# A change to a kernel

A Trainium2 kernel in Tile. Each change is traced through the code before it is run; then its result is given, and at the end why.

## The inputs

From the reference program:

~~~python
D_MODEL = 2048
BATCH = 1
SEQ = 256
DEPTH = 2
NORM_EPS = 1e-6
MLSTM_HEADS = 8
MLSTM_DQK = D_MODEL // 16
MLSTM_DV = D_MODEL // 8
MLSTM_CHUNK = 64
SSD_D_INNER = D_MODEL
SSD_HEADDIM = 64
SSD_HEADS = SSD_D_INNER // SSD_HEADDIM
SSD_STATE = 128
SSD_GROUPS = 8
SSD_CONV = 4
SSD_CHUNK = 128
ATTN_HEADS = 16
ATTN_HEAD_DIM = D_MODEL // ATTN_HEADS
MOBA_BLOCK = 256
MOBA_TOPK = 3
MOBA_Q_CHUNK = 16
ROPE_THETA = 10000.0
D_FF = (8 * D_MODEL + 3 * 256 - 1) // (3 * 256) * 256
MLSTM_QK_W = MLSTM_HEADS * MLSTM_DQK
MLSTM_V_W = MLSTM_HEADS * MLSTM_DV
SSD_BC_W = SSD_GROUPS * SSD_STATE
SSD_XBC_W = SSD_D_INNER + 2 * SSD_BC_W
IN_SPLITS = (MLSTM_QK_W, MLSTM_QK_W, MLSTM_V_W, MLSTM_V_W, MLSTM_HEADS, MLSTM_HEADS,
             SSD_D_INNER, SSD_XBC_W, SSD_HEADS)
IN_COLS = sum(IN_SPLITS)
MIX_W = MLSTM_V_W + SSD_D_INNER
kernel_name = 'hybrid_mlstm_ssd_moba_block'
~~~

The reference program's inputs, by name, type and shape:

~~~text
x: float32 [1, 256, 2048]
l0_norm_mix: float32 [2048]
l0_w_in: float32 [2048, 12336]
l0_mlstm_gate_bias: float32 [16]
l0_mlstm_norm: float32 [2048]
l0_ssd_conv_w: float32 [4, 4096]
l0_ssd_conv_b: float32 [4096]
l0_ssd_dt_bias: float32 [32]
l0_ssd_a_log: float32 [32]
l0_ssd_d: float32 [32]
l0_ssd_norm: float32 [2048]
l0_w_out: float32 [4096, 2048]
l0_norm_ffn: float32 [2048]
l0_ffn_gate: float32 [2048, 5632]
l0_ffn_up: float32 [2048, 5632]
l0_ffn_down: float32 [5632, 2048]
l1_norm_mix: float32 [2048]
l1_w_qkv: float32 [2048, 6144]
l1_w_o: float32 [2048, 2048]
l1_norm_ffn: float32 [2048]
l1_ffn_gate: float32 [2048, 5632]
l1_ffn_up: float32 [2048, 5632]
l1_ffn_down: float32 [5632, 2048]
final_norm: float32 [2048]
~~~

## The kernel

This version passes the check below. Parts that the changes do not touch are left out, as marked.

~~~python
from contextlib import ExitStack
import numpy as np
import concourse.bass as bass
import concourse.tile as tile
from concourse import mybir
from concourse._compat import with_exitstack
F32 = mybir.dt.float32
F32R = mybir.dt.float32r
AF = mybir.ActivationFunctionType
OP = mybir.AluOpType
AX = mybir.AxisListType
PSUM = bass.MemoryType.PSUM
DRAM = bass.MemoryType.DRAM
P = 128
T = 256
NT = T // P
D = 2048
KD = D // P
DFF = 5632
STRIP = 512
KC = 2
EPS = 1e-6
NEG = -1e30
MH, MDK, MDV = 8, 128, 256
SH, SHD, SG = 32, 64, 8
AH, AHD = 16, 128
C_Q, C_K, C_V, C_O, C_I, C_F, C_Z, C_X, C_B, C_C, C_DT = (
    0, 1024, 2048, 4096, 6144, 6152, 6160, 8208, 10256, 11280, 12304)
WARM = (8, 8)
SPACE = {"raw": 6, "sum": 2, "wh": 6, "wl": 6, "xa": 8, "sk": 3, "s": 9, "vh": 2}
PLAN = {
    "bc": "PPPPPPPP", "xz": "PPPPPPPP", "qk0": "PPPPPPPP", "w1": ("PSPSPSPP", "PSPSPSPP"),
    "v0": "PPPSPSPP", "o": "PPPSPSPP", "qk1": "PPPSPSPP", "v1": "PPPSPSPP", "w2": ("PPPSPSPP", "PPPSPSPP"),
    "x": "PSPSPSPP", "x0": "PPPSPSPP", "down4": ("PSPSPSPP", "PSPSPSPP"), "down3": ("PSPSPP", "PPPSPP"),
    "av0": "PPPSPSPP", "aq": "PPPSPSPP", "av1": "PPPSPSPP", "wo": ("PPPPPPPP", "PPPSPSPP"),
}
def _host_constants():
    idx = np.arange(P)
    ident = np.eye(P, dtype=np.float32)
    tri = np.where(idx[None, :] >= idx[:, None], 0.0, NEG).astype(np.float32)
    upto = np.ascontiguousarray(tri.T)
    mask_ls = np.concatenate([upto, np.zeros((P, P), np.float32), upto], axis=1)
    half = AHD // 2
    expo = -np.arange(half, dtype=np.float32) / np.float32(half)
    inv = np.power(10000.0, expo.astype(np.float64)).astype(np.float32)
    ang = (np.arange(T, dtype=np.float32)[:, None] * inv[None, :]).astype(np.float64)
    cos, sin = np.cos(ang).astype(np.float32), np.sin(ang).astype(np.float32)
    by_tok = np.stack([cos, -sin, sin], axis=1).reshape(NT, P, 3 * half)
    rope = np.ascontiguousarray(by_tok.transpose(1, 0, 2).reshape(P, NT * 3 * half))
    return {"ident": ident, "mask_sl": tri, "mask_ls": mask_ls, "rope": rope}
@with_exitstack
def hybrid_trunk(ctx: ExitStack, tc: tile.TileContext, a: dict, out: bass.AP):
    nc = tc.nc
    def pool(name, **kw):
        return ctx.enter_context(tc.tile_pool(name=name, bufs=1, **kw))
    pad = pool("pad")
    pad.tile([P, 32], F32, name="pad")
    big = pool("big")
    cst = pool("cst")
    sml = pool("sml")
    tmp = pool("tmp")
    psm = pool("psm", space=PSUM)
    drp = pool("drp", space=DRAM)
    x_in = a["x"][0]
    out2 = out[0]
    def home(tag):
        return lambda shape, name, dt=F32: big.tile(shape, dt, tag=tag, name=name, bufs=SPACE[tag])
    xa_home, sk_home, s_home, vh_home = home("xa"), home("sk"), home("s"), home("vh")
    def t2(shape, name, dt=F32):
        return tmp.tile(shape, dt, tag="tmp", name=name, bufs=9)
    def tiny(shape, tag):
        return sml.tile(shape, F32, tag=tag, name=tag, bufs=2)
    turn = [0]
    AUX = (6, 7, 4, 5)
    def bank(i, name):
        return psm.tile([P, 512], F32, tag=f"b{i}", name=name)
    def aux_bank(name):
        turn[0] += 1
        return bank(AUX[(turn[0] - 1) % len(AUX)], name)
    ones = cst.tile([P, P], F32, name="ones")
    nc.gpsimd.memset(ones, 1.0)
    xin = [big.tile([P, D], F32, tag="xr", name=f"xin{t}", bufs=2) for t in range(NT)]
    def load_x(lo, n):
        for t in range(NT):
            nc.sync.dma_start(xin[t][:, lo:lo + n], x_in[t * P:(t + 1) * P, lo:lo + n])
    load_x(0, T)
    rows = cst.tile([P, P], F32, name="rows")
    by_row = lambda nm: a[nm].rearrange("(a b) -> a b", b=P)
    nc.scalar.dma_start(rows[:16, :], by_row("l0_norm_mix"))
    def warm_up(n):
        b = aux_bank("warm")
        for _ in range(n):
            ins = nc.tensor.matmul(b[:, :P], ones, ones, start=True, stop=True).ins
        return ins
    ident = cst.tile([P, P], F32, name="ident")
    nc.scalar.dma_start(ident, a["ident"])
    pv = cst.tile([P, P], F32, name="pv")
    pr = aux_bank("p_rows")
    with tc.issue_after(warm_up(WARM[0])):
        rows_turned = nc.tensor.transpose(pr[:, :16], rows[:16, :], ident[:16, :16]).ins
    nc.vector.tensor_copy(pv[:, :16], pr[:, :16])
    G_MIX0, G_FFN0, G_MIX1, G_FFN1, G_ML, G_SS, G_CB = 0, 16, 32, 48, 64, 80, 96
    square = cst.tile([P, 1], F32, name="square")
    nc.scalar.activation(square, ones[:, :1], AF.Square)
    mhalf = cst.tile([P, 16], F32, name="mhalf")
    nc.gpsimd.memset(mhalf, -0.5)
    def rsqrt_mean(dst, src, n):
        m = tiny([P, 16], "rs")
        w = src.shape[-1]
        nc.vector.tensor_scalar(m[:, :w], src, 1.0 / n, EPS, op0=OP.mult, op1=OP.add)
        nc.gpsimd.tensor_tensor(dst, m[:, :w], mhalf[:, :w], op=OP.pow)
    def split(h, l, src, gain=None):
        if gain is None:
            nc.scalar.copy(h, src)
            nc.vector.tensor_sub(l, src, h.bitcast(F32))
        else:
            fresh[0] = nc.scalar.activation(h, src, AF.Copy, scale=gain).ins
            fresh[1] = nc.vector.scalar_tensor_tensor(l, src, gain, h.bitcast(F32), op0=OP.mult, op1=OP.subtract).ins
    last, cast, nth, fresh = [None], [None], [None], [None, None]
    clock = [0]
    held = [False]
    pending = []
    def later(wait, name, fn, *args):
        pending.append((clock[0] + wait, len(pending), name, fn, args))
    def run_until(keep):
        while pending:
            nxt = min(pending, key=lambda p: p[:2])
            if keep(nxt):
                break
            pending.remove(nxt)
            nxt[3](*nxt[4])
    def tick():
        clock[0] += 1
        run_until(lambda p: held[0] or p[0] > clock[0])
    def need(name):
        if any(q[2] == name for q in pending):
            assert not held[0], name
            run_until(lambda p: not any(q[2] == name for q in pending))
    class KT:
        def __init__(self, name, n, home, sums=None):
            self.name, self.pairs, self.home = name, [None] * (n // 2), home
            self.sums, self.sum_home = {}, sums or {}
        def pair(self, j):
            if self.pairs[j] is None:
                self.pairs[j] = self.home([P, 2, 2, T], f"{self.name}{j}", F32R)
            return self.pairs[j]
        def parts(self, k):
            need((self.name, k // 2))
            b = self.pair(k // 2)
            return b[:, k % 2, 0, :], b[:, k % 2, 1, :]
        def summed(self, j):
            need((self.name, j))
            if j not in self.sums:
                b = self.pair(j)
                xg = t2([P, 2, T], "xg")
                nc.vector.tensor_add(xg, b[:, :, 0, :].bitcast(F32), b[:, :, 1, :].bitcast(F32))
                self.sums[j] = activation_sums(xg, self.sum_home[j])
            return self.sums[j]
    def transpose_split(kt, j, src, gcol):
        b = kt.pair(j)
        pt = aux_bank("p_tr")
        for i in range(2):
            for t in range(NT):
                turned = nc.tensor.transpose(pt[:, i * T + t * P:i * T + (t + 1) * P], src[t][:, i * P:(i + 1) * P], ident)
        pair = pt.rearrange("p (a b) -> p a b", a=2)
        gains = None if gcol is None else [pv[:, gcol + 2 * j + i:gcol + 2 * j + i + 1] for i in range(2)]
        if j in kt.sums:
            xg = t2([P, 2, T], "xg")
            if gains is None:
                nc.scalar.copy(xg, pair)
            else:
                for i in range(2):
                    nc.scalar.activation(xg[:, i, :], pair[:, i, :], AF.Copy, scale=gains[i])
            split(b[:, :, 0, :], b[:, :, 1, :], xg)
            kt.sums[j] = activation_sums(xg, kt.sum_home[j])
        elif gains is None:
            split(b[:, :, 0, :], b[:, :, 1, :], pair)
        else:
            for i in range(2):
                split(b[:, i, 0, :], b[:, i, 1, :], pair[:, i, :], gains[i])
        return turned.ins
    def activation_sums(a, home):
        a11, a12, a21, a22 = a[:, 1, :P], a[:, 0, :P], a[:, 1, P:], a[:, 0, P:]
        sf = t2([P, 4, P], "sf")
        nc.vector.tensor_add(sf[:, 0, :], a21, a22)
        nc.vector.tensor_sub(sf[:, 2, :], a11, a21)
        nc.vector.tensor_sub(sf[:, 1, :], sf[:, 0, :], a11)
        nc.vector.tensor_sub(sf[:, 3, :], a12, sf[:, 1, :])
        sk = home([P, 4, 2, P], "sk", F32R)
        split(sk[:, :, 0, :], sk[:, :, 1, :], sf)
        return sk
    def turn_strip(kt, s, src, gcol, wait, step=0):
        for i in range(2):
            later(wait + i * step, (kt.name, 2 * s + i), transpose_split, kt, 2 * s + i,
                  [x[:, i * T:(i + 1) * T] for x in src], gcol)
    def weights(src, row, summed):
        raw = []
        for w, col in src:
            raw.append(home("raw")([P, 2, STRIP], "raw"))
            nc.sync.dma_start(raw[-1], w[row:row + 2 * P, col:col + STRIP].rearrange("(a p) f -> p a f", p=P))
        def parts(of, n=2):
            h = home("wh")([P, 2, STRIP], "wh", F32R)
            cast[0] = nc.scalar.copy(h[:, :n, :], of[:, :n, :]).ins
            return of, h, n
        def low(of, h, n):
            l = home("wl")([P, 2, STRIP], "wl", F32R)
            last[0] = nc.vector.tensor_sub(l[:, :n, :], of[:, :n, :], h[:, :n, :].bitcast(F32)).ins
            return [(h[:, i, :], l[:, i, :]) for i in range(n)]
        with tc.high_priority(offset=800), tc.issue_after(last[0]), tc.issue_after(cast[0]):
            if not summed:
                return [low(*parts(r)) for r in raw]
            a, b = raw
            sums = home("sum")([P, 2, STRIP], "sums")
            nc.vector.tensor_sub(sums[:, 0, :], b[:, 1, :], a[:, 1, :])
            pa = parts(a)
            nc.vector.tensor_sub(b[:, 1, :], b[:, 0, :], b[:, 1, :])
            pb = parts(b)
            nc.vector.tensor_sub(sums[:, 1, :], b[:, 0, :], sums[:, 0, :])
            b21, b11 = low(*pa)
            ps = parts(sums)
            nc.vector.tensor_sub(a[:, 0, :], a[:, 0, :], sums[:, 1, :])
            b22, t3 = low(*pb)
            pt = parts(a, 1)
            t1, t2_ = low(*ps)
            t4, = low(*pt)
            return b21, b11, b22, t3, t1, t2_, t4
    def block(src, kt, row, plan, after_sums=None, lead=1, ready=None, order=(0, 2, 1, 3)):
        n = len(plan)
        F = [None] * 4
        pre = None
        E = {}
        def add(dst, a, b, start, stop, **kw):
            (ah, al), (bh, bl) = a, b
            nc.tensor.matmul(dst, ah, bh, start=start, stop=False, **kw)
            nc.tensor.matmul(dst, ah, bl, start=False, stop=False, **kw)
            nth[0] = nc.tensor.matmul(dst, al, bh, start=False, stop=stop, **kw).ins
        first_s, last_s = plan.find("S"), plan.rfind("S")
        turn[0] = 0
        group = []
        for j in range(n):
            if plan[j] == "S":
                sk = kt.summed(j)
                held[0] = True
                b21, b11, b22, t3, t1, t2_, t4 = weights(src, row + 2 * j * P, True)
                tok = lambda k, t: tuple(x[:, t * P:(t + 1) * P] for x in kt.parts(k))
                k2, k1 = 2 * j, 2 * j + 1
                a11, a12, a22 = tok(k1, 0), tok(k2, 0), tok(k2, 1)
# ... lines 248 to 250 left out
                for p in (2, 1, 3, 7, 5, 6, 4):
                    if p in (2, 3, 4):
                        i = p - 2
                        fresh = F[i] is None
                        if fresh:
                            F[i] = bank(i, "acc_f")
                        add(F[i], *prod[p], start=fresh, stop=False)
                    else:
                        if p not in E:
                            E[p] = bank({1: 4, 7: 5, 5: 6, 6: 7}[p], "acc_e")
                        add(E[p], *prod[p], start=j == first_s, stop=j == last_s)
                if j == last_s:
                    pre = [t2([P, STRIP], "pre") for _ in range(4)]
                    p1, v, u3, w = pre
                    with tc.high_priority(offset=1600):
                        nc.scalar.copy(p1, E[1])
                        nc.vector.tensor_add(v, p1, E[6])
                        nc.vector.tensor_add(u3, v, E[7])
                        nc.vector.tensor_add(v, v, E[5])
                        nc.vector.tensor_add(w, u3, E[5])
                    if after_sums is not None:
                        after_sums(pre)
            else:
                group.append((j, weights(src, row + 2 * j * P, False)))
                if ready is not None:
                    ready(j, False)
                if len(group) < lead and j < n - 1 and n - j <= lead:
                    continue
                for i in order:
                    t, s = divmod(i, 2)
                    first = F[i] is None
                    if first:
                        F[i] = bank(i, "acc_f")
                    halves = (slice(0, T), slice(T, STRIP)) if lead > 1 and j == n - 1 and i == order[-1] else (slice(0, STRIP),)
                    for cs in halves:
                        for jj, w in group:
                            for kk in range(2):
                                xh, xl = kt.parts(2 * jj + kk)
                                ts = slice(t * P, (t + 1) * P)
                                add(F[i][:, cs], (xh[:, ts], xl[:, ts]), [v[:, cs] for v in w[s][kk]],
                                    start=first and jj == group[0][0] and kk == 0, stop=jj == n - 1 and kk == 1,
                                    skip_group_check=cs.start > 0)
                    if ready is not None and i == 1:
                        with tc.issue_after(nth[0]):
                            ready(j, True)
                group = []
            tick()
            if j == last_s:
                held[0] = False
        return F, pre
    def gathered(F, pre):
        for i in (0, 2, 1, 3):
            if pre is None:
                yield i // 2, i % 2, F[i]
            else:
                with tc.high_priority(offset=1600):
                    nc.vector.tensor_add(pre[i], pre[i], F[i])
                yield i // 2, i % 2, pre[i]
    def sumsq(acc, src):
        j = t2([P, src.shape[-1]], "sq")
        nc.scalar.activation(j, src, AF.Square, accum_out=acc)
    def norm_of(name, ss4):
        ss = tiny([P, NT], "ss")
        nc.vector.tensor_reduce(ss, ss4, axis=AX.X, op=OP.add)
        r = cst.tile([P, NT], F32, name="r" + name)
        rsqrt_mean(r, ss, D)
        return r
    w_in = a["l0_w_in"]
    xt0 = KT("xa", KD, xa_home, {j: s_home for j in range(KD // 2)})
    ss0 = cst.tile([P, NT, 4], F32, name="ss0")
    first_done = []
    def input_part(j):
        return transpose_split(xt0, j, [xin[t][:, j * T:(j + 1) * T] for t in range(NT)], G_MIX0)
    def input_ready(j, behind_products):
        if behind_products:
            if j < 7:
                with tc.high_priority(offset=1200):
                    input_part(j + 1)
            if j == 1:
                first_done.extend((cast[0], last[0], nth[0]))
        elif j == 0:
            load_x(T, T)
        elif j % 2 and j < 7:
            load_x((j + 1) * T, STRIP)
    def bc_block(s, ready=None):
        return block(((w_in, C_B + s * STRIP), (w_in, C_C + s * STRIP)), xt0, 0, PLAN["bc"], ready=ready)
    cb = {}
    bct = {}
    def conv_pair(dst, src, ch):
        pt = aux_bank("p_cv")
        for i in range(2):
            for t in range(NT):
                nc.tensor.transpose(pt[:, i * T + t * P:i * T + (t + 1) * P], src[t][:, i * P:(i + 1) * P], ident)
        cv = t2([P, 2, T], "cv")
        for i in range(2):
            ct = ch + i
            nc.scalar.activation(cv[:, i, :], pt[:, i * T:(i + 1) * T], AF.Identity, bias=convb[:, ct:ct + 1],
                                 scale=convw[:, 96 + ct:97 + ct])
        for i in range(2):
            ct = ch + i
            for tap in range(3):
                sh = 3 - tap
                nc.vector.scalar_tensor_tensor(cv[:, i, sh:], pt[:, i * T:(i + 1) * T - sh],
                                               convw[:, 32 * tap + ct:32 * tap + ct + 1], cv[:, i, sh:],
                                               op0=OP.mult, op1=OP.add)
        th = t2([P, 2, T], "thc")
        nc.scalar.activation(th, cv, AF.Tanh)
        nc.vector.scalar_tensor_tensor(dst, th, 1.0, cv, op0=OP.add, op1=OP.mult)
    def scaled(t, src, r):
        d = t2([P, STRIP], "tok")
        with tc.high_priority(offset=1600):
            nc.scalar.activation(d, src, AF.Copy, scale=r[:, t:t + 1])
        return d
    def bc_done(s, got):
        tok = {}
        for t, i, src in gathered(*got):
            tok[i, t] = scaled(t, src, r0_)
        for i, nm in enumerate("bc"):
            bct[s, i] = s_home([P, 4, T], f"{nm}T{s}")
            for j in range(2):
                later(1 + i, ("bc", s), conv_pair, bct[s, i][:, 2 * j:2 * j + 2, :],
                      [tok[i, t][:, j * T:(j + 1) * T] for t in range(NT)], 16 + 8 * i + 4 * s + 2 * j)
        for j in range(2):
            later(4 + j, "cb", cb_pair, s, j)
    def cb_pair(s, j):
        need(("bc", s))
        cb[2 * s + j] = s_home([P, 2, W3], "cb")
        for g in range(2):
            bT, cT = bct[s, 0][:, 2 * j + g, :], bct[s, 1][:, 2 * j + g, :]
            pcb = aux_bank("p_cb")
            nc.tensor.matmul(pcb[:, :T], bT[:, :P], cT, start=True, stop=True)
            nc.tensor.matmul(pcb[:, T:W3], bT[:, P:], cT[:, P:], start=True, stop=True)
            nc.scalar.copy(cb[2 * s + j][:, g, :], pcb[:, :W3])
    with tc.high_priority(offset=2000):
        with tc.issue_after(rows_turned):
            turned = input_part(0)
        cast[0], last[0] = fresh
        with tc.issue_after(turned):
            warm_up(WARM[1])
    FB = bc_block(0, input_ready)
    settled = ExitStack()
    for ins in first_done:
        settled.enter_context(tc.issue_after(ins))
    for c in range(4):
        for t in range(NT):
            sumsq(ss0[:, t, c:c + 1], xin[t][:, c * STRIP:(c + 1) * STRIP])
    r0_ = norm_of("0", ss0)
    pb = aux_bank("p_rb")
    for t in range(NT):
        dg = t2([P, P], "dg")
        nc.vector.tensor_scalar(dg, ident, r0_[:, t:t + 1], None, op0=OP.mult)
        nc.tensor.matmul(pb[:, t * P:(t + 1) * P], ones, dg, start=True, stop=True)
    rb0 = cst.tile([P, T], F32, name="rb0")
    nc.scalar.copy(rb0, pb[:, :T])
    rh0 = cst.tile([P, NT], F32, name="rh0")
    nc.vector.tensor_scalar(rh0, r0_, 0.5, None, op0=OP.mult)
    bc_done(0, FB)
    W3 = T + P
    mask_sl = cst.tile([P, P], F32, name="mask_sl")
    nc.gpsimd.dma_start(mask_sl, a["mask_sl"])
    r0 = 16
    for nm, n in (("l0_norm_ffn", 16), ("l1_norm_mix", 16), ("l1_norm_ffn", 16),
                  ("l0_mlstm_norm", 16), ("l0_ssd_norm", 16), ("l0_ssd_conv_b", 32)):
        nc.gpsimd.dma_start(rows[r0:r0 + n, :], by_row(nm))
        r0 += n
    pr = aux_bank("p_rows2")
    nc.tensor.transpose(pr[:, :P], rows, ident)
    nc.vector.tensor_copy(pv[:, 16:], pr[:, 16:P])
    gbias = cst.tile([96, 1], F32, name="gbias")
    alog = cst.tile([64, 1], F32, name="alog")
    nc.gpsimd.memset(gbias, 0.0)
    nc.gpsimd.memset(alog, 0.0)
    col1 = lambda v: v.rearrange("(a b) -> a b", b=1)
    nc.gpsimd.dma_start(gbias[0:8], col1(a["l0_mlstm_gate_bias"][8:16]))
    nc.gpsimd.dma_start(gbias[32:64], col1(a["l0_ssd_dt_bias"]))
    nc.gpsimd.dma_start(gbias[64:72], col1(a["l0_mlstm_gate_bias"][0:8]))
    nc.gpsimd.dma_start(alog[32:64], col1(a["l0_ssd_a_log"]))
    d_bc = cst.tile([P, SH], F32, name="d_bc")
    dsrc = a["l0_ssd_d"]
    nc.gpsimd.dma_start(d_bc, bass.AP(tensor=dsrc.tensor, offset=dsrc.offset, ap=[[0, P], [1, SH]]))
    cw_rows = t2([P, P], "cw_rows")
    nc.gpsimd.dma_start(cw_rows, a["l0_ssd_conv_w"].rearrange("j (c p) -> (j c) p", p=P))
    pcw = aux_bank("p_cw")
    nc.tensor.transpose(pcw[:, :P], cw_rows, ident)
    convw = cst.tile([P, P], F32, name="convw")
    nc.vector.tensor_scalar(convw, pcw[:, :P], 0.5, None, op0=OP.mult)
    convb = cst.tile([P, 32], F32, name="convb")
    nc.vector.tensor_scalar(convb, pv[:, G_CB:G_CB + 32], 0.5, None, op0=OP.mult)
    sgn = cst.tile([64, 1], F32, name="sgn")
    nc.gpsimd.memset(sgn[0:32], -1.0)
    nc.gpsimd.memset(sgn[32:64], 1.0)
    lam = cst.tile([64, 1], F32, name="lam")
    nc.scalar.activation(lam, alog, AF.Exp)
    nc.vector.tensor_scalar(lam, lam, -1.0, None, op0=OP.mult)
    wgp = []
    for half in range(2):
        wg = s_home([P, KD // 2, 96], "wg")
        nc.gpsimd.memset(wg, 0.0)
        for lo, c0, n in ((0, C_F, 8), (32, C_DT, 32), (64, C_I, 8)):
            nc.gpsimd.dma_start(wg[:, :, lo:lo + n],
                                w_in[half * D // 2:(half + 1) * D // 2, c0:c0 + n].rearrange("(a p) f -> p a f", p=P))
        wgh = s_home([P, KD // 2, 96], "wgh", F32R)
        wgl = s_home([P, KD // 2, 96], "wgl", F32R)
        split(wgh, wgl, wg)
        wgp.append((wgh, wgl))
    scr = drp.tile([SH + MH, T], F32, name="scr")
    cols = cst.tile([P, NT, P], F32, name="cols")
    ncols = cst.tile([P, NT, P], F32, name="ncols")
    colsrc = t2([P, T], "colsrc")
    CU, CCS, CDT, CEM = 0, 32, 64, 96
    def gate_chain():
        pg = aux_bank("p_gate")
        for k in range(KD):
            xh, xl = xt0.parts(k)
            wgh, wgl = wgp[k // 8]
            nc.tensor.matmul(pg[:96, :T], wgh[:, k % 8, :], xh, start=k == 0, stop=False)
            nc.tensor.matmul(pg[:96, :T], wgh[:, k % 8, :], xl, start=False, stop=False)
            nc.tensor.matmul(pg[:96, :T], wgl[:, k % 8, :], xh, start=False, stop=k == KD - 1)
        gate = t2([96, T], "gate")
        nc.vector.tensor_mul(gate, pg[:96, :T], rb0[:96])
        gv = t2([64, T], "gv")
        nc.vector.tensor_scalar(gv, gate[0:64], gbias[0:64], sgn, op0=OP.add, op1=OP.mult)
        u = t2([8, T], "u")
        nc.vector.tensor_scalar(u, gate[64:72], gbias[64:72], None, op0=OP.add)
        ab = t2([64, T], "ab")
        nc.vector.scalar_tensor_tensor(ab, gv, -1.0, gv, op0=OP.mult, op1=OP.max)
        nc.scalar.activation(ab, ab, AF.Exp, scale=-1.0)
        den = t2([64, T], "den")
        nc.vector.tensor_scalar(den, ab, 2.0, None, op0=OP.add)
        nc.vector.reciprocal(den, den)
        zz = sk_home([64, 4, T], "zz")
        z, z2, pp, sp = zz[:, 0, :], zz[:, 1, :], zz[:, 2, :], zz[:, 3, :]
        nc.vector.tensor_mul(z, ab, den)
        nc.vector.tensor_mul(z2, z, z)
        nc.vector.tensor_scalar(pp, z2, 1.0 / 17, None, op0=OP.mult)
        for n in (15, 13, 11, 9, 7, 5, 3):
            nc.vector.scalar_tensor_tensor(pp, pp, 1.0 / n, z2, op0=OP.add, op1=OP.mult)
        nc.vector.scalar_tensor_tensor(pp, pp, 1.0, z, op0=OP.add, op1=OP.mult)
        nc.vector.tensor_scalar(gv, gv, 0.0, None, op0=OP.max)
# ... lines 490 to 508 left out
    def gate_columns():
        pc = aux_bank("p_cols")
        for t in range(NT):
            nc.tensor.transpose(pc[:, t * P:(t + 1) * P], colsrc[:, t * P:(t + 1) * P], ident)
        nc.vector.tensor_copy(cols, pc[:, :T].rearrange("p (a b) -> p a b", a=NT))
        nc.vector.tensor_scalar(ncols, cols, -1.0, None, op0=OP.mult)
    settled.close()
    later(2, "gates", gate_chain)
    later(6, "gates", gate_columns)
    def decay_rows(first, home):
        need("gates")
        rb = home([P, 2, W3], "rows2")
        for lo, l0, n in ((0, 0, T), (T, P, P)):
            nc.gpsimd.dma_start(rb[:, :, lo:lo + n],
                                bass.AP(tensor=scr.tensor, offset=scr.offset + first * T + l0,
                                        ap=[[0, P], [T, 2], [1, n]]))
        for lo in (0, T):
            nc.vector.tensor_add(rb[:, :, lo:lo + P], rb[:, :, lo:lo + P],
                                 mask_sl[:, None, :].to_broadcast([P, 2, P]))
        return rb
    def decay(e, bias):
        nc.scalar.activation(e[:, :T], e[:, :T], AF.Exp, bias=bias[0])
        nc.scalar.activation(e[:, T:], e[:, T:], AF.Exp, bias=bias[1])
        return e
# ... lines 533 to 538 left out
        for t, i, src in gathered(*got):
# ... lines 540 to 552 left out
    def x_pair(s, j, tok, y):
        xs = t2([P, 2, T], "xs")
        conv_pair(xs, tok, 4 * s + 2 * j)
        px = aux_bank("p_xs")
        for t in range(NT):
            for i in range(2):
                nc.tensor.transpose(px[:, t * T + i * P:t * T + (i + 1) * P], xs[:, i, t * P:(t + 1) * P], ident)
        nc.scalar.copy(y[:, :, j * T:(j + 1) * T], px.rearrange("p (a b) -> p a b", a=NT))
    def ssd_decay(s, j, y, zg):
        need("cb")
        h0 = 8 * s + 2 * j
        es = decay_rows(MH + h0, s_home if j % 2 else sk_home)
        for hh in range(2):
            h = h0 + hh
            e = decay(es[:, hh, :], [ncols[:, t, CCS + h:CCS + h + 1] for t in range(NT)])
            for t, sl in ((0, slice(0, T)), (1, slice(T, W3))):
                nc.vector.scalar_tensor_tensor(e[:, sl], e[:, sl], cols[:, t, CDT + h:CDT + h + 1],
                                               cb[h // 8][:, (h // 4) % 2, sl], op0=OP.mult, op1=OP.mult)
        later(1, ("y", s), ssd_out, s, j, es, y, zg)
# ... lines 572 to 574 left out
        py = aux_bank("p_y")
# ... lines 576 to 591 left out
    def ssd_gate(s, g, y, zg):
        cs = slice(g * T, (g + 1) * T)
        nc.vector.tensor_mul(y[:, :, cs], y[:, :, cs], zg[:, :, cs])
        ssg = tiny([P, NT], "ssg")
        for t in range(NT):
            sumsq(ssg[:, t:t + 1], y[:, t, cs])
        rr = tiny([P, NT], "rrg")
        rsqrt_mean(rr, ssg, T)
        for t in range(NT):
            nc.scalar.activation(y[:, t, cs], y[:, t, cs], AF.Copy, scale=rr[:, t:t + 1])
        later(1, ("sx", 2 * s + g), transpose_split, sx, 2 * s + g, [y[:, t, cs] for t in range(NT)], G_SS)
# ... lines 603 to 605 left out
    def qk_done(g, got):
        tok = {}
        for t, i, src in gathered(*got):
# ... lines 609 to 613 left out
        for i in range(2):
            qk[g, i] = sk_home([P, 4, T], f"qk{i}")
            for j in range(2):
                later(1 + i, ("qk", g), qk_pair, qk[g, i][:, 2 * j:2 * j + 2, :],
                      [tok[i, t][:, j * T:(j + 1) * T] for t in range(NT)])
    def qk_pair(dst, src):
        pt = aux_bank("p_qt")
        for i in range(2):
            for t in range(NT):
                nc.tensor.transpose(pt[:, i * T + t * P:i * T + (t + 1) * P], src[t][:, i * P:(i + 1) * P], ident)
        nc.scalar.copy(dst, pt.rearrange("p (a b) -> p a b", a=2))
    mx = KT("mx", KD, s_home, {j: sk_home for j in range(KD // 2)})
    vh, em = {}, {}
    def qk_block(g, plan):
        qk_done(g, block(((w_in, C_Q + g * STRIP), (w_in, C_K + g * STRIP)), xt0, 0, plan))
    def v_block(g, plan, wait):
        for i in range(2):
            later(wait + i, ("e", g), mlstm_scores, g, i)
        got = block(((w_in, C_V + 2 * g * STRIP), (w_in, C_V + (2 * g + 1) * STRIP)), xt0, 0, plan)
        for i in range(2):
            vh[2 * g + i] = vh_home([P, NT, 2, MDV + 8], f"v{i}")[:, :, :, :MDV + 1]
            nc.gpsimd.memset(vh[2 * g + i][:, :, :, MDV:MDV + 1], 1.0)
        for t, i, src in gathered(*got):
            with tc.high_priority(offset=1600 if got[1] is None else 400):
                nc.scalar.activation(vh[2 * g + i][:, t, :, :MDV], src.rearrange("p (a b) -> p a b", a=2),
                                     AF.Copy, scale=r0_[:, t:t + 1])
    def mlstm_scores(g, i):
        need(("qk", g))
        es = decay_rows(4 * g + 2 * i, s_home)
        em[2 * g + i] = es
        for hh in range(2):
            h = 4 * g + 2 * i + hh
            e = decay(es[:, hh, :], [cols[:, t, CU + h:CU + h + 1] for t in range(NT)])
            qT, kT = qk[g, 0][:, 2 * i + hh, :], qk[g, 1][:, 2 * i + hh, :]
            ps = aux_bank("p_s")
            nc.tensor.matmul(ps[:, :T], kT[:, :P], qT, start=True, stop=True)
            nc.tensor.matmul(ps[:, T:W3], kT[:, P:], qT[:, P:], start=True, stop=True)
            nc.vector.scalar_tensor_tensor(e, ps[:, :W3], MDK ** -0.5, e, op0=OP.mult, op1=OP.mult)
# ... lines 652 to 664 left out
    def mlstm_norm(s):
# ... lines 666 to 680 left out
        for t in range(NT):
            for i in range(2):
                nc.scalar.activation(hm[:, t, i, :MDV], hm[:, t, i, :MDV], AF.Copy,
                                     scale=rr[:, 2 * t + i:2 * t + i + 1])
    def o_block(g, plan):
        for i in range(2):
            later(1 + i, ("hm", g), mlstm_out, 2 * g + i)
# ... lines 688 to 691 left out
        for t, i, src in gathered(*got):
# ... lines 693 to 699 left out
    xr_ = xin
    def project(w, row, kt, plans, done=None):
        for b in range(2):
            c0 = 2 * b * STRIP
            dst = [xr_[t][:, c0 + i * STRIP:c0 + (i + 1) * STRIP] for t in range(NT) for i in range(2)]
            got = block(((w, c0), (w, c0 + STRIP)), kt, row, plans[b])
            for t, i, src in gathered(*got):
                with tc.high_priority(offset=1600 if got[1] is None else 400):
                    nc.vector.tensor_add(dst[2 * t + i], dst[2 * t + i], src)
            if done is not None:
                for s in (2 * b, 2 * b + 1):
                    done(s)
    def next_x(name, gcol, sums, waits=(1, 2, 1, 2)):
        nx = KT("x" + name, KD, xa_home, sums)
        nx.sums = {j: None for j in sums}
        ss = cst.tile([P, NT, 4], F32, name="ss" + name)
        def done(s):
            cs = slice(s * STRIP, (s + 1) * STRIP)
            turn_strip(nx, s, [xr_[t][:, cs] for t in range(NT)], gcol, waits[s])
            for t in range(NT):
                sumsq(ss[:, t, s:s + 1], xr_[t][:, cs])
        return nx, ss, done
# ... lines 722 to 732 left out
    def ffn(xt, r, wg_, wu_, wd, name, finish, begin=None):
        def hidden(hT, i, s, plan):
            F, pre = block(((wg_, s * STRIP), (wu_, s * STRIP)), xt, 0, plan)
            got = {(t, i): src for t, i, src in gathered(F, pre)}
            hs = []
            for t in range(NT):
                g, u = got[t, 0], got[t, 1]
                h = t2([P, STRIP], "h")
                nc.scalar.activation(h, g, AF.Silu, scale=r[:, t:t + 1])
                nc.vector.scalar_tensor_tensor(h, u, r[:, t:t + 1], h, op0=OP.mult, op1=OP.mult)
                hs.append(h)
            turn_strip(hT, i, hs, None, 1)
        def down(hT, first, n, last):
            for q in range(2):
                c0 = 2 * q * STRIP
                dst = [xr_[t][:, c0 + n_ * STRIP:c0 + (n_ + 1) * STRIP] for t in range(NT) for n_ in range(2)]
                def add_all(what):
                    for d, x in zip(dst, what):
                        nc.vector.tensor_add(d, d, x)
                if last and begin is not None:
                    begin(2 * q)
                    begin(2 * q + 1)
                tail = last and q and name == "b"
                F, _ = block(((wd, c0), (wd, c0 + STRIP)), hT, first * STRIP, PLAN[f"down{n}"][q], add_all,
                             lead=2 if tail else 1, order=(0, 1, 2, 3) if tail else (0, 2, 1, 3))
                if tail:
                    finish_last(F)
                    continue
                with tc.high_priority(offset=1600):
                    add_all(F)
                if last:
                    for s in (2 * q, 2 * q + 1):
                        finish(s)
        first = 0
        for n in (4, 4, 3):
            over = s_home if n == 3 else sk_home
            hT = KT(f"h{name}{first}", 4 * n, s_home, {1: s_home, 3: over, 5: over})
            hT.sums = {j: None for j in range(2 * n) if "S" in [p[j] for p in PLAN[f"down{n}"]]}
            for i in range(n):
                hidden(hT, i, first + i, PLAN["x" if first + i else "x0"])
            down(hT, first, n, first + n == DFF // STRIP)
            first += n
    xt2, ss2, finish_ffn0 = next_x("2", G_MIX1, {1: sk_home, 3: sk_home, 5: sk_home})
    ffn(xt1, r1, a["l0_ffn_gate"], a["l0_ffn_up"], a["l0_ffn_down"], "a", finish_ffn0)
    HALF = AHD // 2
    rope = cst.tile([P, NT, 3, HALF], F32, name="rope")
    nc.gpsimd.tensor_copy(rope[:, 0, 0, 0:1], r1[:, 0:1])
    nc.scalar.dma_start(rope, a["rope"].rearrange("p (a b c) -> p a b c", a=NT, b=3))
    mask_ls = cst.tile([P, W3], F32, name="mask_ls")
# ... lines 782 to 788 left out
    scale = AHD ** -0.5
    parts = (slice(0, P), slice(P, W3))
    aq, av = {}, {}
    def rope_block(g, plan):
        F, pre = block(((w_qkv, g * STRIP), (w_qkv, D + g * STRIP)), xt2, 0, plan)
        tok = {}
        for t, i, src in gathered(F, pre):
# ... lines 796 to 810 left out
        for hh in range(4):
            later(3 + hh // 2, ("oh", g, hh // 2), attend, g, hh)
    def values(g, plan):
        F, pre = block(((w_qkv, 2 * D + 2 * g * STRIP), (w_qkv, 2 * D + (2 * g + 1) * STRIP)), xt2, 0, plan)
        for i in range(2):
            av[2 * g + i] = s_home([P, NT, STRIP], f"av{i}")
        for t, i, src in gathered(F, pre):
            with tc.high_priority(offset=1600 if pre is None else 400):
                nc.scalar.activation(av[2 * g + i][:, t, :], src, AF.Copy, scale=r2[:, t:t + 1])
    def attend(g, hh):
# ... lines 821 to 831 left out
        for i in range(2):
            nc.scalar.activation(pr_[:, parts[i]], pr_[:, parts[i]], AF.Exp, bias=mx_[:, i:i + 1], scale=scale,
                                 accum_out=mx_[:, 2 + i:3 + i])
        rs = tiny([P, 2], "rsx")
        nc.vector.reciprocal(rs, mx_[:, 2:4])
        for i in range(2):
            nc.scalar.activation(pr_[:, parts[i]], pr_[:, parts[i]], AF.Copy, scale=rs[:, i:i + 1])
        later(1, ("oh", g, hh // 2), attend_turn, g, hh, pr_)
    def attend_turn(g, hh, pr_):
        pt = aux_bank("p_pt")
        for j in range(3):
            nc.tensor.transpose(pt[:, j * P:(j + 1) * P], pr_[:, j * P:(j + 1) * P], ident)
        pT = t2([P, W3], "pT")
        nc.scalar.copy(pT, pt[:, :W3])
        later(1, ("o", 2 * g + hh // 2), attend_out, g, hh, pT)
    def attend_out(g, hh, pT):
        vv = av[g]
        po = aux_bank("p_o")
        hs = slice(hh * AHD, (hh + 1) * AHD)
        nc.tensor.matmul(po[:, :T], vv[:, 0, hs], pT[:, :T], start=True, stop=False)
        nc.tensor.matmul(po[:, P:T], vv[:, 1, hs], pT[:, T:], start=False, stop=True)
        ob = oT.pair(2 * g + hh // 2)
        split(ob[:, hh % 2, 0, :], ob[:, hh % 2, 1, :], po[:, :T])
    values(0, PLAN["av0"])
    rope_block(0, PLAN["aq"])
    rope_block(1, PLAN["aq"])
    values(1, PLAN["av1"])
    rope_block(2, PLAN["aq"])
    rope_block(3, PLAN["aq"])
    xt3, ss3, done3 = next_x("3", G_FFN1, {1: vh_home, 3: vh_home, 5: sk_home})
    project(a["l1_w_o"], 0, oT, PLAN["wo"], done3)
    r3 = norm_of("3", ss3)
    gain = {}
    def begin_ffn1(s):
        if s % 2 == 0:
            gain["pair"] = sk_home([P, 2, STRIP], "gf")
        gain[s] = gain["pair"][:, s % 2, :]
        fsrc = a["final_norm"]
        nc.scalar.dma_start(gain[s], bass.AP(tensor=fsrc.tensor, offset=fsrc.offset + s * STRIP, ap=[[0, P], [1, STRIP]]))
    ssf = [cst.tile([P, 5], F32, name=f"ssf{t}") for t in range(NT)]
    def finish_ffn1(s):
        cs = slice(s * STRIP, (s + 1) * STRIP)
        for t in range(NT):
            sumsq(ssf[t][:, s:s + 1], xr_[t][:, cs])
            nc.vector.tensor_mul(xr_[t][:, cs], xr_[t][:, cs], gain[s])
    def finish_last(F):
        for t in range(NT):
            for s in (2, 3):
                lo, f = s * STRIP, F[2 * t + s - 2]
                whole = t == 0 or s == 2
                for n, (cs, fs) in enumerate([(slice(lo, lo + STRIP), slice(0, STRIP))] if whole else
                                             [(slice(lo + i * T, lo + (i + 1) * T), slice(i * T, (i + 1) * T)) for i in range(2)]):
                    with tc.high_priority(offset=1600):
                        nc.vector.tensor_add(xr_[t][:, cs], xr_[t][:, cs], f[:, fs])
                    sumsq(ssf[t][:, s + n:s + n + 1], xr_[t][:, cs])
            ss = tiny([P, 1], "ss_f")
            nc.vector.tensor_reduce(ss, ssf[t][:, :4 + t], axis=AX.X, op=OP.add)
            rf = tiny([P, 1], "rf")
            rsqrt_mean(rf, ss, D)
            for c in range(4):
                cs = slice(c * STRIP, (c + 1) * STRIP)
                if c > 1:
                    nc.vector.scalar_tensor_tensor(xr_[t][:, cs], xr_[t][:, cs], rf, gain[c], op0=OP.mult, op1=OP.mult)
                else:
                    nc.scalar.activation(xr_[t][:, cs], xr_[t][:, cs], AF.Copy, scale=rf)
                (nc.sync if t else nc.scalar).dma_start(out2[t * P:(t + 1) * P, cs], xr_[t][:, cs])
    ffn(xt3, r3, a["l1_ffn_gate"], a["l1_ffn_up"], a["l1_ffn_down"], "b", finish_ffn1, begin_ffn1)
_INS = ['x', 'l0_norm_mix', 'l0_w_in', 'l0_mlstm_gate_bias', 'l0_mlstm_norm', 'l0_ssd_conv_w', 'l0_ssd_conv_b',
        'l0_ssd_dt_bias', 'l0_ssd_a_log', 'l0_ssd_d', 'l0_ssd_norm', 'l0_w_out', 'l0_norm_ffn', 'l0_ffn_gate',
        'l0_ffn_up', 'l0_ffn_down', 'l1_norm_mix', 'l1_w_qkv', 'l1_w_o', 'l1_norm_ffn', 'l1_ffn_gate', 'l1_ffn_up',
        'l1_ffn_down', 'final_norm']
_CONSTS = _host_constants()
def kernel(**inputs):
    import concourse.bacc as bacc
    from concourse.bass_utils import run_bass_kernel_spmd
    nc = bacc.Bacc("TRN2", target_bir_lowering=False, num_devices=1, dynamic_dma_scratch_size=8192)
    arrays, args = {}, {}
    for name, v in [(n, inputs[n]) for n in _INS] + list(_CONSTS.items()):
        v = np.ascontiguousarray(v)
        arrays[f"in_{name}"] = v
        args[name] = nc.dram_tensor(f"in_{name}", v.shape, mybir.dt.from_np(v.dtype), kind="ExternalInput").ap()
    out = nc.dram_tensor("out_0", (1, T, D), F32, kind="ExternalOutput").ap()
    with tile.TileContext(nc) as tc:
        hybrid_trunk(tc, args, out)
    r = run_bass_kernel_spmd(nc, [arrays], core_ids=[0])
    return r.results[0]["out_0"]
~~~

## The check

Each version is built for the chip and then run in the instruction-level simulator with its race detector on. The run must end, and the outputs must be finite and agree with the reference within bounds. A version can fail by a data race, a semaphore race, a deadlock, NaN or inf, wrong values, a read of memory that it has not written, or a refusal by the build. The simulator fills memory that was never written with NaN and refuses most reads of bytes that still belong to an earlier tile. Tile gives a tile its slot at its first write; tiles of one tag take their slots in the order in which the code first writes them, while other ready work may be reordered; a deadlock over slots is found when the kernel is built.

## Change 1, to the kernel above

~~~diff
--- before.py
+++ after.py
@@ -26,7 +26,7 @@
 AH, AHD = 16, 128
 C_Q, C_K, C_V, C_O, C_I, C_F, C_Z, C_X, C_B, C_C, C_DT = (
     0, 1024, 2048, 4096, 6144, 6152, 6160, 8208, 10256, 11280, 12304)
-WARM = (8, 8)
+WARM = (7, 8)
 SPACE = {"raw": 6, "sum": 2, "wh": 6, "wl": 6, "xa": 8, "sk": 3, "s": 9, "vh": 2}
 PLAN = {
     "bc": "PPPPPPPP", "xz": "PPPPPPPP", "qk0": "PPPPPPPP", "w1": ("PSPSPSPP", "PSPSPSPP"),
@@ -86,14 +86,14 @@
     load_x(0, T)
     rows = cst.tile([P, P], F32, name="rows")
     by_row = lambda nm: a[nm].rearrange("(a b) -> a b", b=P)
+    ident = cst.tile([P, P], F32, name="ident")
+    nc.scalar.dma_start(ident, a["ident"])
     nc.scalar.dma_start(rows[:16, :], by_row("l0_norm_mix"))
     def warm_up(n):
         b = aux_bank("warm")
         for _ in range(n):
             ins = nc.tensor.matmul(b[:, :P], ones, ones, start=True, stop=True).ins
         return ins
-    ident = cst.tile([P, P], F32, name="ident")
-    nc.scalar.dma_start(ident, a["ident"])
     pv = cst.tile([P, P], F32, name="pv")
     pr = aux_bank("p_rows")
     with tc.issue_after(warm_up(WARM[0])):
@@ -111,8 +111,8 @@
         nc.gpsimd.tensor_tensor(dst, m[:, :w], mhalf[:, :w], op=OP.pow)
     def split(h, l, src, gain=None):
         if gain is None:
-            nc.scalar.copy(h, src)
-            nc.vector.tensor_sub(l, src, h.bitcast(F32))
+            fresh[0] = nc.scalar.copy(h, src).ins
+            fresh[1] = nc.vector.tensor_sub(l, src, h.bitcast(F32)).ins
         else:
             fresh[0] = nc.scalar.activation(h, src, AF.Copy, scale=gain).ins
             fresh[1] = nc.vector.scalar_tensor_tensor(l, src, gain, h.bitcast(F32), op0=OP.mult, op1=OP.subtract).ins
@@ -224,7 +224,8 @@
             t1, t2_ = low(*ps)
             t4, = low(*pt)
             return b21, b11, b22, t3, t1, t2_, t4
-    def block(src, kt, row, plan, after_sums=None, lead=1, ready=None, order=(0, 2, 1, 3)):
+    def block(src, kt, row, plan, after_sums=None, lead=1, ready=None, order=(0, 2, 1, 3),
+              first_weights=None):
         n = len(plan)
         F = [None] * 4
         pre = None
@@ -271,7 +272,7 @@
                     if after_sums is not None:
                         after_sums(pre)
             else:
-                group.append((j, weights(src, row + 2 * j * P, False)))
+                group.append((j, first_weights if j == 0 and first_weights else weights(src, row + 2 * j * P, False)))
                 if ready is not None:
                     ready(j, False)
                 if len(group) < lead and j < n - 1 and n - j <= lead:
@@ -283,13 +284,17 @@
                         F[i] = bank(i, "acc_f")
                     halves = (slice(0, T), slice(T, STRIP)) if lead > 1 and j == n - 1 and i == order[-1] else (slice(0, STRIP),)
                     for cs in halves:
+                        apart = cs.start > 0
+                        if apart:
+                            F.append(bank(4, "acc_last"))
+                        dst = F[4][:, :T] if apart else F[i][:, cs]
                         for jj, w in group:
                             for kk in range(2):
                                 xh, xl = kt.parts(2 * jj + kk)
                                 ts = slice(t * P, (t + 1) * P)
-                                add(F[i][:, cs], (xh[:, ts], xl[:, ts]), [v[:, cs] for v in w[s][kk]],
-                                    start=first and jj == group[0][0] and kk == 0, stop=jj == n - 1 and kk == 1,
-                                    skip_group_check=cs.start > 0)
+                                add(dst, (xh[:, ts], xl[:, ts]), [v[:, cs] for v in w[s][kk]],
+                                    start=(first or apart) and jj == group[0][0] and kk == 0,
+                                    stop=jj == n - 1 and kk == 1)
                     if ready is not None and i == 1:
                         with tc.issue_after(nth[0]):
                             ready(j, True)
@@ -318,22 +323,60 @@
     w_in = a["l0_w_in"]
     xt0 = KT("xa", KD, xa_home, {j: s_home for j in range(KD // 2)})
     ss0 = cst.tile([P, NT, 4], F32, name="ss0")
-    first_done = []
-    def input_part(j):
+    marks = {}
+    def behind(j):
+        stack = ExitStack()
+        for ins in marks[j]:
+            stack.enter_context(tc.issue_after(ins))
+        return stack
+    def input_turn(j):
         return transpose_split(xt0, j, [xin[t][:, j * T:(j + 1) * T] for t in range(NT)], G_MIX0)
     def input_ready(j, behind_products):
         if behind_products:
             if j < 7:
                 with tc.high_priority(offset=1200):
-                    input_part(j + 1)
-            if j == 1:
-                first_done.extend((cast[0], last[0], nth[0]))
-        elif j == 0:
-            load_x(T, T)
-        elif j % 2 and j < 7:
-            load_x((j + 1) * T, STRIP)
-    def bc_block(s, ready=None):
-        return block(((w_in, C_B + s * STRIP), (w_in, C_C + s * STRIP)), xt0, 0, PLAN["bc"], ready=ready)
+                    input_turn(j + 1)
+            marks[j] = cast[0], last[0], nth[0]
+        elif j < 7:
+            load_x((j + 1) * T, T)
+    def first_pair(src, turns_after, warm):
+        raw = []
+        for w, col in src:
+            raw.append(home("raw")([P, 2, STRIP], "raw"))
+            nc.sync.dma_start(raw[-1], w[:2 * P, col:col + STRIP].rearrange("(a p) f -> p a f", p=P))
+        b = xt0.pair(0)
+        pt = aux_bank("p_tr")
+        with tc.issue_after(turns_after):
+            for i in range(2):
+                for t in range(NT):
+                    turned = nc.tensor.transpose(pt[:, i * T + t * P:i * T + (t + 1) * P],
+                                                 xin[t][:, i * P:(i + 1) * P], ident).ins
+        with tc.issue_after(turned):
+            warm_up(warm)
+        pair = pt.rearrange("p (a b) -> p a b", a=2)
+        high = [home("wh")([P, 2, STRIP], "wh", F32R) for _ in raw]
+        low = [home("wl")([P, 2, STRIP], "wl", F32R) for _ in raw]
+        def tied():
+            stack = ExitStack()
+            for ins in (last[0], cast[0]):
+                stack.enter_context(tc.issue_after(ins))
+            return stack
+        def staged(s, k):
+            with tied():
+                split(high[s][:, k, :], low[s][:, k, :], raw[s][:, k, :])
+            cast[0], last[0] = fresh
+        for k in range(2):
+            g = pv[:, G_MIX0 + k:G_MIX0 + k + 1]
+            with tied() if k else ExitStack():
+                split(b[:, k, 0, :], b[:, k, 1, :], pair[:, k, :], g)
+            cast[0], last[0] = fresh
+            staged(0, k)
+        for k in range(2):
+            staged(1, k)
+        return [[(h[:, k, :], l[:, k, :]) for k in range(2)] for h, l in zip(high, low)]
+    def bc_block(s, ready=None, first=None):
+        return block(((w_in, C_B + s * STRIP), (w_in, C_C + s * STRIP)), xt0, 0, PLAN["bc"], ready=ready,
+                     first_weights=first)
     cb = {}
     bct = {}
     def conv_pair(dst, src, ch):
@@ -382,18 +425,14 @@
             nc.tensor.matmul(pcb[:, T:W3], bT[:, P:], cT[:, P:], start=True, stop=True)
             nc.scalar.copy(cb[2 * s + j][:, g, :], pcb[:, :W3])
     with tc.high_priority(offset=2000):
-        with tc.issue_after(rows_turned):
-            turned = input_part(0)
-        cast[0], last[0] = fresh
-        with tc.issue_after(turned):
-            warm_up(WARM[1])
-    FB = bc_block(0, input_ready)
-    settled = ExitStack()
-    for ins in first_done:
-        settled.enter_context(tc.issue_after(ins))
+        first = first_pair(((w_in, C_B), (w_in, C_C)), rows_turned, WARM[1])
+    FB = bc_block(0, input_ready, first)
     for c in range(4):
-        for t in range(NT):
-            sumsq(ss0[:, t, c:c + 1], xin[t][:, c * STRIP:(c + 1) * STRIP])
+        with behind((2, 3, 5, 6)[c]):
+            for t in range(NT):
+                sumsq(ss0[:, t, c:c + 1], xin[t][:, c * STRIP:(c + 1) * STRIP])
+    settled = behind(6)
+    settled.__enter__()
     r0_ = norm_of("0", ss0)
     pb = aux_bank("p_rb")
     for t in range(NT):
@@ -407,6 +446,7 @@
     bc_done(0, FB)
     W3 = T + P
     mask_sl = cst.tile([P, P], F32, name="mask_sl")
+    nc.gpsimd.tensor_copy(mask_sl[:, :1], xin[NT - 1][:, 5 * T:5 * T + 1])
     nc.gpsimd.dma_start(mask_sl, a["mask_sl"])
     r0 = 16
     for nm, n in (("l0_norm_ffn", 16), ("l1_norm_mix", 16), ("l1_norm_ffn", 16),
@@ -446,6 +486,7 @@
     for half in range(2):
         wg = s_home([P, KD // 2, 96], "wg")
         nc.gpsimd.memset(wg, 0.0)
+        nc.gpsimd.tensor_copy(wg[:, 0, 95:], xin[NT - 1][:, 5 * T:5 * T + 1])
         for lo, c0, n in ((0, C_F, 8), (32, C_DT, 32), (64, C_I, 8)):
             nc.gpsimd.dma_start(wg[:, :, lo:lo + n],
                                 w_in[half * D // 2:(half + 1) * D // 2, c0:c0 + n].rearrange("(a p) f -> p a f", p=P))
@@ -868,6 +909,9 @@
         gain[s] = gain["pair"][:, s % 2, :]
         fsrc = a["final_norm"]
         nc.scalar.dma_start(gain[s], bass.AP(tensor=fsrc.tensor, offset=fsrc.offset + s * STRIP, ap=[[0, P], [1, STRIP]]))
+    def gain_at(cs):
+        lo = cs.start % STRIP
+        return gain[cs.start // STRIP][:, lo:lo + cs.stop - cs.start]
     ssf = [cst.tile([P, 5], F32, name=f"ssf{t}") for t in range(NT)]
     def finish_ffn1(s):
         cs = slice(s * STRIP, (s + 1) * STRIP)
@@ -875,26 +919,37 @@
             sumsq(ssf[t][:, s:s + 1], xr_[t][:, cs])
             nc.vector.tensor_mul(xr_[t][:, cs], xr_[t][:, cs], gain[s])
     def finish_last(F):
+        pieces = {0: [(2 * STRIP, F[0]), (3 * STRIP, F[1])],
+                  1: [(2 * STRIP, F[2]), (3 * STRIP, F[3]), (3 * STRIP + T, F[4][:, :T])]}
         for t in range(NT):
-            for s in (2, 3):
-                lo, f = s * STRIP, F[2 * t + s - 2]
-                whole = t == 0 or s == 2
-                for n, (cs, fs) in enumerate([(slice(lo, lo + STRIP), slice(0, STRIP))] if whole else
-                                             [(slice(lo + i * T, lo + (i + 1) * T), slice(i * T, (i + 1) * T)) for i in range(2)]):
-                    with tc.high_priority(offset=1600):
-                        nc.vector.tensor_add(xr_[t][:, cs], xr_[t][:, cs], f[:, fs])
-                    sumsq(ssf[t][:, s + n:s + n + 1], xr_[t][:, cs])
-            ss = tiny([P, 1], "ss_f")
-            nc.vector.tensor_reduce(ss, ssf[t][:, :4 + t], axis=AX.X, op=OP.add)
+            x = xr_[t]
+            done = 2
+            for n, (lo, f) in enumerate(pieces[t]):
+                w = f.shape[-1]
+                with tc.high_priority(offset=1600):
+                    nc.vector.tensor_add(x[:, lo:lo + w], x[:, lo:lo + w], f)
+                if t == 0 or n != 1:
+                    cs = slice(lo, lo + w)
+                else:
+                    cs = slice(lo, lo + T)
+                if n == len(pieces[t]) - 1:
+                    so_far = tiny([P, 1], "so_far")
+                    nc.vector.tensor_reduce(so_far, ssf[t][:, :done], axis=AX.X, op=OP.add)
+                    nc.vector.tensor_scalar(so_far, so_far, 1.0 / D, EPS, op0=OP.mult, op1=OP.add)
+                sumsq(ssf[t][:, done:done + 1], x[:, cs])
+                nc.vector.tensor_mul(x[:, cs], x[:, cs], gain_at(cs))
+                done += 1
             rf = tiny([P, 1], "rf")
-            rsqrt_mean(rf, ss, D)
-            for c in range(4):
-                cs = slice(c * STRIP, (c + 1) * STRIP)
-                if c > 1:
-                    nc.vector.scalar_tensor_tensor(xr_[t][:, cs], xr_[t][:, cs], rf, gain[c], op0=OP.mult, op1=OP.mult)
+            with tc.high_priority(offset=1600):
+                nc.vector.scalar_tensor_tensor(rf, ssf[t][:, done - 1:done], 1.0 / D, so_far, op0=OP.mult, op1=OP.add)
+                nc.gpsimd.tensor_tensor(rf, rf, mhalf[:, :1], op=OP.pow)
+            c1, c2 = 640, 1344
+            for cs in (slice(c1, c2), slice(0, c1), slice(c2, D)):
+                if cs.start == 0:
+                    nc.scalar.activation(x[:, cs], x[:, cs], AF.Copy, scale=rf)
                 else:
-                    nc.scalar.activation(xr_[t][:, cs], xr_[t][:, cs], AF.Copy, scale=rf)
-                (nc.sync if t else nc.scalar).dma_start(out2[t * P:(t + 1) * P, cs], xr_[t][:, cs])
+                    nc.vector.tensor_scalar(x[:, cs], x[:, cs], rf, None, op0=OP.mult)
+                (nc.scalar if t and cs.start == 0 else nc.sync).dma_start(out2[t * P:(t + 1) * P, cs], x[:, cs])
     ffn(xt3, r3, a["l1_ffn_gate"], a["l1_ffn_up"], a["l1_ffn_down"], "b", finish_ffn1, begin_ffn1)
 _INS = ['x', 'l0_norm_mix', 'l0_w_in', 'l0_mlstm_gate_bias', 'l0_mlstm_norm', 'l0_ssd_conv_w', 'l0_ssd_conv_b',
         'l0_ssd_dt_bias', 'l0_ssd_a_log', 'l0_ssd_d', 'l0_ssd_norm', 'l0_w_out', 'l0_norm_ffn', 'l0_ffn_gate',
~~~

### Trace

1. The hunks, in order.
- `WARM` becomes (7, 8): seven first warm-up matmuls instead of eight.
- The `ident` tile and its DMA move ahead of the `rows` DMA on the scalar queue.
- `split` without gain now records its two instructions in `fresh`.
- `block` takes `first_weights`, used at j = 0.
- The tail's second half goes to `F[4]` in bank tag b4, and `skip_group_check` goes.
- `marks`, `behind`, `input_turn` and `first_pair` replace `first_done` and `input_part`. x is loaded in 256-column pieces.
- The `sumsq` calls are placed behind `marks`, and `settled` becomes `behind(6)`.
- Two Pool copies from `xin` go into `mask_sl` and `wg`.
- `gain_at` is new and `finish_last` is rewritten: tag "so_far" is new, "ss_f" goes, and the output columns are cut at 640 and 1344.

2. Startup order. Is `ident` written before each use? Its DMA is traced before `warm_up` and before `rows_turned`. `rows[:16, :]` is still loaded before the transpose. `ones` is set before the warm-up matmuls. The banks go warm b6, p_rows b7, p_tr b4, warm b5, as `AUX` gives. Nothing reads the warm banks.

3. `first_pair`, data. `raw[0]` and `raw[1]` receive `w[:2 * P, col:col + STRIP]` with col = C_B and C_C. These are the rows and columns that `weights(src, 0, False)` would load for s = 0. `xin[t][:, 0:256]` was loaded by `load_x(0, T)`. The transposes fill all four 128-column pieces of `pt`, and the gains are `pv[:, 0]` and `pv[:, 1]`, filled by `nc.vector.tensor_copy(pv[:, :16], pr[:, :16])`. `pair[:, k, :]` is [P, 256], matching `b[:, k, 0, :]`. For the weights, `high[s][:, k, :]` is [P, 512], and `staged` covers (0,0), (0,1), (1,0), (1,1), so every half is written. The returned `[[(h, l) for k] for s]` has the form that `w[s][kk]` indexes, the same as the list of `low(*parts(r))`.

4. Could the slots or edges of `first_pair` form a cycle? The tiles `high[0]`, `high[1]` are created in that order and first written in that order, and so are the `low` tiles. Two of six slots are used in each of raw, wh and wl. `tied()` enters `last[0]` and `cast[0]`, both None at the start, but at k = 0 the expression `tied() if k else ExitStack()` picks the empty stack. Then `cast[0], last[0] = fresh` sets both from the gain branch, which fills `fresh[0]` and `fresh[1]`. The later `staged` calls get them from the new lines of the no-gain branch. `fresh` is a shared list created before the first call. Every edge points to an earlier traced instruction, so this chain has no cycle.

5. x loads. With `first_weights` at j = 0, `ready(0, False)` calls `load_x(256, 256)`, and the products then call `input_turn(1)`, which reads columns 256..511. At j = 3, columns 1024..1279 are loaded before `input_turn(4)`. At j = 6 the load is 1792..2047 and the turn is 7. At j = 7 neither happens. All 2048 columns are loaded, each before its reader. `marks[j]` is set for j = 0..7 when i == 1, so keys 2, 3, 5 and 6 exist at the `behind` calls.

6. Can `behind` hang? For c = 0 the `sumsq` sits behind the instructions of j = 2, and for c = 3 behind those of j = 6. Everything in `block` is traced earlier. Does anything in `block` need a slot held by a later tile? xt0 has `sums` empty, so its splits take no tmp slot, and the "sq" tiles come afterwards. `settled.__enter__()` returns the stack, and `settled.close()` still pops it. The `with behind(...)` stacks close before it is opened, so the nesting is sound.

7. Pool copies. `mask_sl[:, :1]` takes `xin[1][:, 1280:1281]`, loaded at j = 4, and the DMA then overwrites the whole tile, a write-after-write that the framework orders. For `wg[:, 0, 95:]`, the shape is [P, 1] on both sides and both operands are in SBUF, legal for Pool. Is column 95 overwritten? The DMAs cover 0..7, 32..63 and 64..71, so it keeps an x value. Does that value spoil the gates? It reaches only row 95 of `pg`, because each stationary column feeds one output row. `gate` is then read as `gate[0:64]` and `gate[64:72]`. Lines 490 to 508 are left out; no printed line reads row 95, and its value is finite.

8. The tail block. The plan is `down3` q = 1, "PPPSPP", with n = 6 and lead = 2. At j = 0, 1 and 2, n - j exceeds 2, so each group has one member. j = 3 is S. At j = 4 the group is held, and j = 5 processes jj = 4, 5. For i = 3 the halves are 0..255 and 256..511. The first half adds to `F[3][:, :256]` with start False, and its last matmul stops. The second half is `apart`: `F[4]` comes from `bank(4, "acc_last")`, started at jj = 4, kk = 0 and stopped at jj = 5, kk = 1. Therefore `F[3][:, 256:]` holds j = 0, 1, 2 and `F[4][:, :256]` holds j = 4, 5, while the S part arrives through `add_all(pre)`. The sum is complete.

9. Bank b4 was `E[1]` at j = 3. That tile is read by `nc.scalar.copy(p1, E[1])`, which needs nothing from the tail, so the slot frees. `F[4]` starts its own bank, so its `start` clears the bits of no open group.

10. Does reading columns 256..511 of `F[3]`, whose own last matmul has stop False, trip a group check? `attend_out` does the same in the given kernel: `po[:, :T]` starts with stop False, only `po[:, P:T]` stops, and all of `po[:, :T]` is read. By the Trainium skill's PSUM page, stop has no observable effect on the data. The old `skip_group_check` belonged to a matmul after the bank's group had closed, and that matmul is now in b4.

11. `finish_last`, t = 0. n = 0 adds `F[0]` to 1024..1535 and squares into column 2. n = 1 adds `F[1]` to 1536..2047, forms `so_far` from columns 0..2 and squares into column 3. `rf` = col3/D + so_far, which already holds the partial mean plus EPS, and then goes to the power -0.5.
For t = 1, n = 0 fills column 2. n = 1 adds all 512 columns of `F[3]`, but squares and multiplies 1536..1791 only. n = 2 adds `F[4]` to 1792..2047, `so_far` takes columns 0..3, and the square goes to column 4. `done` is 5, within [P, 5], and `rf` reads column 4. Columns 1792..2047 are untouched by gain before the last add.

12. Gain and output. Columns 0..1023 received gain in `finish_ffn1`. `gain_at(1792..2047)` gives `gain[3][:, 256:512]`, and the others start at 0 of their strip. Each column is multiplied once, after its square, and the final passes multiply by `rf` alone. The slices 640..1344, 0..640 and 1344..2048 tile D exactly, and each is stored after its scaling. `mhalf[:, :1]` and `rf` are SBUF, so the Pool power is legal in place. The "so_far" tag replaces "ss_f" at equal size.

13. Is any PSUM bank shared by two engines at once? VectorE reads `F[3]` in b3 while TensorE writes b4, different banks, and each read follows its own tile's last matmul by tracked dependency.

14. Weighing: no fault appears in the printed lines. The riskiest access is the 512-column read of `F[3]` with its right half short of the last group. It is closed by the `F[4]` piece at `3 * STRIP + T` and by the `attend_out` pattern. Next is the x value left in column 95 of `wg`, closed by the slices of `gate`. The version is expected to pass.

Verdict before the run: it passes the check (chance of passing: 88 in 100).

### Result

The version passed the check.

## Why change 1 passed

A near version produced NaN or inf:

~~~text
NonfiniteError: p_tr_303 has 32768 nan elements, 100%
~~~

From that version to this one:

~~~diff
--- before.py
+++ after.py
@@ -338,8 +338,6 @@
                     input_turn(j + 1)
             marks[j] = cast[0], last[0], nth[0]
-        elif j == 0:
-            load_x(T, T)
-        elif j in (1, 4, 5):
-            load_x((1, None, None, 2, 3)[j - 1] * STRIP, STRIP)
+        elif j < 7:
+            load_x((j + 1) * T, T)
     def first_pair(src, turns_after, warm):
         raw = []
@@ -449,5 +447,5 @@
     W3 = T + P
     mask_sl = cst.tile([P, P], F32, name="mask_sl")
-    nc.gpsimd.tensor_copy(mask_sl[:, :1], xin[NT - 1][:, 2 * STRIP:2 * STRIP + 1])
+    nc.gpsimd.tensor_copy(mask_sl[:, :1], xin[NT - 1][:, 5 * T:5 * T + 1])
     nc.gpsimd.dma_start(mask_sl, a["mask_sl"])
     r0 = 16
@@ -489,5 +487,5 @@
         wg = s_home([P, KD // 2, 96], "wg")
         nc.gpsimd.memset(wg, 0.0)
-        nc.gpsimd.tensor_copy(wg[:, 0, 95:], xin[NT - 1][:, 2 * STRIP:2 * STRIP + 1])
+        nc.gpsimd.tensor_copy(wg[:, 0, 95:], xin[NT - 1][:, 5 * T:5 * T + 1])
         for lo, c0, n in ((0, C_F, 8), (32, C_DT, 32), (64, C_I, 8)):
             nc.gpsimd.dma_start(wg[:, :, lo:lo + n],
~~~

The easiest place to break is the x load that feeds each transpose. In `block`, `ready(j, False)` runs before the products of j, and `ready(j, True)` then calls `input_turn(j + 1)`, which reads columns (j + 1)·256 to (j + 1)·256 + 255. The line `load_x((j + 1) * T, T)` loads exactly those columns at the same j: at j = 3, 1024..1279 for turn 4; at j = 6, 1792..2047 for turn 7.

The near version loaded 256..511 at j = 0, 512..1023 at j = 1, 1024..1535 at j = 4 and 1536..2047 at j = 5. At j = 3, `input_turn(4)` therefore transposed columns 1024..1279 before the code had issued their load. Tile orders a read only behind writes already traced, so nothing made it wait, and the simulator's NaN fill went through the PE. The message names a `p_tr` tile with 32768 NaN elements, which is 128 × 256: one `pair[:, i, :]` as the gain split reads it, likely that of turn 4. Turns 5, 6 and 7 were covered by the loads at j = 4 and 5.

The deciding rule comes from the code order and the check's NaN fill: a load must be traced before its reader.

On a chip. No chip run of this version is shown, and a pass in the simulator leaves that open.

The trace in hindsight. The forecast was right, and step 5 decided it: it ran the loads against the turns and included j = 3. Step 2 is false in "warm b6, p_rows b7": `pr = aux_bank("p_rows")` is called before `warm_up(WARM[0])`, so p_rows takes b6 and the first warm tile b7; b4 and b5 are right. Step 7 is false in "no printed line reads row 95": `nc.vector.tensor_mul(gate, pg[:96, :T], rb0[:96])` reads it, though only `gate[0:64]` and `gate[64:72]` are used afterwards in print. Step 7 also rested on left-out lines of `gate_chain`, and step 10 partly on the pattern in `attend_out`. The pass settles both doubts for the checker: the value in column 95 and the read of `F[3]` with its right half not stopped.

To carry over. When a change re-cuts the loads of a tile that a pipelined loop consumes, tabulate for every trip which columns have been loaded in code order and which the next transpose reads, including the middle trips.
